# A change to a kernel

A Trainium2 kernel in raw Bass. Each change is traced through the code before it is run; then its result is given, and at the end why.

## The inputs

From the reference program:

~~~python
D_MODEL = 1024
BATCH = 1
SEQ = 256
DEPTH = 2
CHUNK = 64
Q_BLOCK = 128
HEAD_DIM = 64
N_HEADS_FOX = 6
N_HEADS_SB = 5
N_HEADS_DSA = 5
W_FOX = N_HEADS_FOX * HEAD_DIM
W_SB = N_HEADS_SB * HEAD_DIM
W_DSA = N_HEADS_DSA * HEAD_DIM
KV_LATENT = 128
N_IDX_HEADS = 4
IDX_DIM = 64
TOPK_MAX = 256
ROPE_THETA = 500000.0
ROPE_DIM = HEAD_DIM // 4
D_FF = 2816
N_BRANCH = 3
EPS = 1e-6
D_IN = 3 * W_FOX + N_HEADS_FOX + 3 * W_SB + W_DSA + KV_LATENT + N_IDX_HEADS * IDX_DIM + IDX_DIM + N_IDX_HEADS + N_BRANCH * D_MODEL
GRID_W = 64
CTX_LEN = 256
N_MOD = 9
NA_HEADS = 8
NA_HEAD_DIM = 64
NA_WIDTH = NA_HEADS * NA_HEAD_DIM
NA_KH = 8
NA_KW = 16
POOL_WINDOWS = (2, 4, 8, 16)
POOL_GROUPS = len(POOL_WINDOWS)
POOL_WIDTH = D_MODEL - NA_WIDTH
POOL_GROUP_DIM = POOL_WIDTH // POOL_GROUPS
EVEN_IN_WIDTH = 3 * NA_WIDTH + POOL_WIDTH
EVEN_MIX_WIDTH = NA_WIDTH + POOL_WIDTH
CONV_WIDTH = D_MODEL
CONV_K = 3
N_EVEN = (DEPTH + 1) // 2
N_ODD = DEPTH // 2
RMS_EPS = 1e-6
NEG_INF = -1e30
def setup_inputs(seed=0):
    out = dict(first_inputs(seed))
    for name, value in second_inputs(seed + 1).items():
        if name != "x":
            out[name + "_2"] = value
    return out
def setup_inputs(seed=0):
    import zlib
    import numpy as np
    out = dict(_drawn_inputs(seed))
    spreads = {}
    factors = {'g_kv_latent': 6.521,
     'g_idx_k': 2.759,
     'g_ffn2': 3.691,
     'mod_b_2': 3.161,
     'norm_g_2': 3.961,
     'na_rpb_2': 8.0,
     'final_g_2': 2.828}
    for name, (base, spread) in spreads.items():
        noise = np.random.default_rng([zlib.crc32(name.encode()), seed]).standard_normal(out[name].shape)
        drawn = base * np.exp(spread * noise) if base else spread * noise
        out[name] = jnp.asarray(drawn.astype(out[name].dtype))
    for name, factor in factors.items():
        out[name] = (out[name] * factor).astype(out[name].dtype)
    return out
~~~

## The kernel

This version passes the check below. Parts that the changes do not touch are left out, as marked.

~~~python
from contextlib import ExitStack
import concourse.bass as bass
import numpy as np
from concourse import mybir
ALU = mybir.AluOpType
ACT = mybir.ActivationFunctionType
F32 = mybir.dt.float32
F32R = mybir.dt.float32r
AX_X = mybir.AxisListType.X
P = 128
SEQ = 256
NB = SEQ // P
D = 1024
DC = D // P
# ... lines 15 to 24 left out
NEG = -1e30
UNIT = 2048
RING = 3
QA, KA, VA, FA = 0, 384, 768, 1152
QB, KB, VB = 1158, 1478, 1798
QC, CKV, QI, KI, WI, GATES = 2118, 2438, 2566, 2822, 2886, 2890
NPJ = GATES
NA_H = 8
NMOD = 9
# ... lines 34 to 41 stand in the diff
def constants():
    i = np.arange(P)
    parts = []
    def add(name, a):
        a = np.asarray(a, np.float32)
        full = np.zeros((P, a.shape[1]), np.float32)
        full[:a.shape[0]] = a
        at = sum(p.shape[1] for p in parts)
# ... lines 50 to 55 stand in the diff
    add("before", i[:, None] < i[None, :])
    add("after", i[:, None] > i[None, :])
    add("flip8", 8.0 * np.kron(np.eye(2), np.eye(64)[::-1]))
    k = np.arange(SEQ)
    for b in range(NB):
        q = b * P + i
        add(f"chunks{b}", np.where(k[None, :(b + 1) * P] // CHUNK > q[:, None] // CHUNK, NEG, 0.0))
    col = np.arange(64)
    start = np.clip(col - 8, 0, 64 - 16)
    ok = (col[None, :] >= start[:, None]) & (col[None, :] < start[:, None] + 16)
    add("window", np.tile(np.where(ok, 0.0, NEG), (2, 1)))
    pos = np.arange(SEQ, dtype=np.float32)
    inv = np.float32(500000.0) ** (-np.arange(0, 16, 2, dtype=np.float32) / np.float32(16))
    ang = (pos[:, None] * inv[None, :].astype(np.float32)).astype(np.float32)
    for name, f in (("cos", np.cos), ("sin", np.sin)):
        t = f(ang).astype(np.float32).reshape(NB, P, 8)
        add(name, t.transpose(1, 0, 2).reshape(P, NB * 8))
    return np.concatenate(parts, 1)
def pool_matrices():
    t = np.arange(SEQ)
    out = np.zeros((P, 4, NB, SEQ), np.float32)
    for g, w in enumerate((2, 4, 8, 16)):
        lo, hi = np.clip(t - w // 2, 0, SEQ), np.clip(t - w // 2 + w, 0, SEQ)
        s = np.arange(SEQ)
        a = ((s[:, None] >= lo[None]) & (s[:, None] < hi[None])) / (hi - lo)[None].astype(np.float64)
        a = (a - (s[:, None] == t[None])).astype(np.float32)
# ... lines 82 to 84 left out
def program(nc, t, out):
    with ExitStack() as ctx:
        made = {}
        def sem(name):
            if name not in made:
                made[name] = ctx.enter_context(nc.semaphore(name))
            return made[name]
        def sb(name, shape, dt=F32):
            return ctx.enter_context(nc.sbuf_tensor(name, shape, dt))
        ps = ctx.enter_context(nc.psum_tensor("ps", [P, 8, 512], F32))
# ... lines 95 to 97 left out
        X = sb("X", [P, NB, D])
        C = sb("C", [P, NB, D])
# ... lines 100 to 103 left out
        cst = sb("cst", [P, NCST])
        W0 = 5120
        arena = sb("arena", [P, W0 + 2 * NPJ + 6 * 1024])
        NV = P * len(t["vector_chunks"])
        vec = sb("vec", [P, NV])
        small = sb("small", [P, 512])
# ... lines 110 to 116 stand in the diff
            return cst[0:rows, at:at + n]
        ident, ones = cc("ident"), cc("ones").broadcast_to([P, P])
        xn = arena[:, 0:2048].rearrange("p (b d) -> p b d", b=NB)
        hf = arena[:, 2048:4096].rearrange("p (c t) -> p c t", c=DC)
        sg = arena[:, 4096:4608].rearrange("p (b f) -> p b f", b=NB)
        av = arena[:, 4608:5120].rearrange("p (b f) -> p b f", b=NB)
        PJ = arena[:, W0:W0 + 2 * NPJ].rearrange("p (b n) -> p b n", b=NB)
        GT = arena[:, W0 + 2 * NPJ:].rearrange("p (b n) -> p b n", b=NB)
        TT = arena[:, 0:20 * 256].rearrange("p (c t) -> p c t", c=20)
# ... lines 126 to 128 left out
        units = []
        pool_units = []
        def add_unit(*parts):
            units.append(parts)
            return len(units) - 1
        def kn1(w, row0, rows, n0, n):
            return w[row0:row0 + rows, n0:n0 + n]
        def kn(w, k0, nk, n0, n):
            return w[k0 * P:(k0 + nk) * P, n0:n0 + n].rearrange("(c p) n -> p c n", p=P)
        phases = []
        def phase(kind, **kw):
            phases.append(dict(kind=kind, **kw))
        x_writes = [0, 0]
        def ffn(w_gu, w_down, x, rstd=None, gate=None):
            u0 = len(units)
            units.extend([None] * (3 * GROUPS))
            phase("ffn", u0=u0, gu=w_gu, down=w_down, x=x, rstd=rstd, gate=gate,
                  f=sum(p["kind"] == "ffn" for p in phases))
            x_writes[x is C] += NB
        def norm(x, gain, shift=None):
            k = sum(p["kind"] == "norm" for p in phases)
            phase("norm", x=x, gain=gain, shift=shift, writes=x_writes[x is C], k=k)
            return rst[:, 2 * k:2 * k + 2] if shift is None else None
        def wide_group(w, n0, n, evac):
            us = []
            for k0 in (0, 4):
                u = add_unit((kn(w, k0, 4, n0, n), 0, 4, n, P))
                us.append((u, [(k0 + c, P, c * n) for c in range(4)]))
            return us, n, evac
        rst = small[:, 464:492]
        scrap = small[:, 492:493]
        eps = small[:, 493:494]
        unit_rms = [work[:, 3584 + b * P:3584 + (b + 1) * P] for b in range(NB)]
        def vcols(name, k):
            r = VEC_ROWS[name] + k
# ... lines 164 to 170 stand in the diff
                    if part == 0:
                        n0, n, ev = next(groups)
                    j, c = divmod(part, 4)
                    if c == 0:
                        u = add_unit((kn(w, 4 * j, 4, n0, n), 0, 4, n, P))
                        if n == 512:
                            pool_units.append(u)
                    out.append(("part", u, j, c, n, ev))
                    part = (part + 1) % 8
# ... lines 180 to 186 stand in the diff
        for l in range(DEPTH):
            rstd = norm(X, vcols("g_ffn1", l * DC))
            ffn(t["w_ffn1_gu"][l], t["w_ffn1_down"][l], X, rstd)
            rstd = norm(X, vcols("g_mix", l * DC))
            w = t["w_in"][l]
            def projected(n0, n1, *more):
                return wide_group(w, n0, n1 - n0, ("copy", [PJ[:, b, n0:n1] for b in range(NB)], *more))
            phase("dense", groups=[projected(*ends) for ends in PJ_FIRST], rstd=rstd, after_norm=True, conditions=l == 0, later=True)
# ... lines 195 to 202 stand in the diff
            phase("turn", src=[[PJ[:, b, at + c:at + min(c + P, n)] for b in range(NB)]
                               for at, n in ((QA, HF * HD), (QB, HS * HD), (QC, HX * HD)) for c in range(0, n, P)])
            gs = []
            for n0 in (0, 512):
                for r, (name, rows) in enumerate((("w_up_fox", HF * HD), ("w_up_sb", HS * HD), ("w_up_dsa", HX * HD))):
                    w = t[name][l]
                    full = rows // P
                    parts = [(kn(w, 0, full, n0, 512), 0, full, 512, P)]
                    ks = [(3 * r + c, P, c * 512) for c in range(full)]
                    if rows % P:
                        parts.append((kn1(w, full * P, rows % P, n0, 512), full * 512, 1, 512, rows % P))
                        ks.append((3 * r + full, rows % P, full * 512))
                    gs.append(([(add_unit(*parts), ks)], 512, ("merge", r, n0)))
            phase("dense", groups=gs)
            phase("turn", src=[[C[:, b, k * P:(k + 1) * P] for b in range(NB)] for k in range(DC)])
            c_read = len(phases)
            phase("dense", groups=[wide_group(t["w_out"][l], n0, 512, ("add", n0)) for n0 in (0, 512)])
# ... lines 220 to 222 left out
        phases[-1]["gains"] = [0]
        phase("final", second=False, x=X, writes=x_writes[0])
        x_writes[0] += NB
        def mcols(l, j, s):
            return modc[:, l, j * DC:(j + 1) * DC, s]
        for l in range(DEPTH):
            norm(X, mcols(l, 1, 0), mcols(l, 0, 0))
            ffn(t["ffn_w13_2"][l, 0], t["ffn_w2_2"][l, 0], X, gate=(2, l, 0))
            if l == 0:
                norm(C, mcols(l, 1, 1), mcols(l, 0, 1))
                ffn(t["ffn_w13_2"][l, 0], t["ffn_w2_2"][l, 0], C, gate=(2, l, 1))
            norm(X, mcols(l, 4, 0), mcols(l, 3, 0))
            if l == 0:
                w = t["even_w_in_2"][0]
                phase("dense", after_norm=True,
                      groups=[wide_group(w, n0, 512, ("copy", [PJ[:, b, n0:n0 + 512] for b in range(NB)]))
                              for n0 in range(0, 2048, 512)])
                norm(C, mcols(l, 4, 1), mcols(l, 3, 1))
                c_read = len(phases)
                phase("dense", after_norm=True,
# ... lines 243 to 249 stand in the diff
                                   for k in range(4)])
                wo = t["even_w_out_2"][0]
            else:
                w = t["conv_w_in_2"][0]
                phase("dense", after_norm=True,
                      groups=[wide_group(w, n0, 512, ("copy", [GT[:, b, n0:n0 + 512] for b in range(NB)]))
                              for n0 in range(0, 3072, 512)])
                phase("conv")
                wo = t["conv_w_out_2"][0]
            phase("dense", gate=(5, l, 0), groups=[wide_group(wo, n0, 512, ("addgate", n0)) for n0 in (0, 512)])
            x_writes[0] += NB
            norm(X, mcols(l, 7, 0), mcols(l, 6, 0))
            ffn(t["ffn_w13_2"][l, 1], t["ffn_w2_2"][l, 1], X, gate=(8, l, 0))
            if l == 0:
                phases[-1]["gains"] = [1]
        phase("final", second=True, x=X, writes=x_writes[0])
        NU = len(units)
# ... lines 267 to 273 stand in the diff
            if ph["kind"] == "beside":
                inside = ph
            if ph["kind"] == "beside_end":
                ph["pieces"] = inside["pieces"]
                u = inside["end"]
                continue
            if ph["kind"] == "ffn":
                u = ph["u0"] + 3 * GROUPS
            elif "groups" in ph:
                u = ph["groups"][-1][0][-1][0] + 1
        def close_phase(e, eng):
            eng.drain().then_inc(sem(f"phases_{e}"), 1)
        def open_phase(e, eng, n):
            if n and not phases[n]["kind"] in ("norm", "ffn", "final") and not phases[n].get("after_norm"):
# ... lines 288 to 290 left out
        def ahead(pace, kind):
            return pace[kind][0] if kind == "latent" else pace[kind]
# ... lines 293 to 298 left out
        def turned_copier(eng, take, copy, read, turned="heads_turned"):
            def copy_turned(src, odd, first=0):
                behind = 0
                for m in range(0, len(src), 2):
                    behind += 1
                    if odd is None or (m // 2) % 2 == odd:
                        take(turned, behind)
                        behind = 0
                        for j, blocks in enumerate(src[m:m + 2]):
                            rows = blocks[0].shape[-1]
                            i = copy(TT[0:rows, first + m + j, :], ps[0:rows, (m // 2) % 4, j * SEQ:(j + 1) * SEQ])
                        i.then_inc(sem(read), 1)
                if behind:
                    take(turned, behind)
            return copy_turned
        def linker(eng, name):
            n = [0]
            def link(i):
                n[0] += 1
                i.then_inc(sem(name), 1)
                eng.wait_ge(sem(name), n[0])
            return link
        def regions(u):
            return [(P, 0, UNIT)] if units[u] is None else [(rows, at, at + c * n) for _, at, c, n, rows in units[u]]
        def raw_count(u):
            return sum(2 if units[v] is None else len(units[v]) for v in range(u % RING, u + 1, RING))
        def reads_before(n):
            return sum(len(p["groups"]) for p in phases[:n]
                       if p["kind"] == "dense" and p["groups"][0][2][0] not in ("add", "addgate"))
# ... lines 328 to 335 left out
        def wait_lo(eng, u, lead=0):
            eng.wait_ge(s_lo, lead * RING + (u + 1))
            if u in pool_units:
                eng.wait_ge(s_lo_pool, pool_units.index(u) + 1)
# ... lines 340 to 353 left out
        class Beside:
# ... lines 355 to 358 left out
            def item(self, n):
# ... lines 360 to 365 left out
        def written(eng, ph, b):
            if ph["writes"]:
                eng.wait_ge(sem("c_written" if ph["x"] is C else "x_written"), ph["writes"] - NB + b + 1)
# ... lines 369 to 398 left out
        def softmax_items():
            items = []
            for h in range(HF):
                for b in range(NB):
                    n = (b + 1) * P
                    adds = [(ident, cc("causal"), b * P, P),
                            (ident[0:HF, h:h + 1].broadcast_to([HF, P]), csT[:, 0:n], 0, n)]
                    items.append(dict(q=TT[rows_of(h), h // 2, b * P:(b + 1) * P],
# ... lines 407 to 409 left out
            for h in range(HX):
                for b in range(NB):
                    n = (b + 1) * P
                    items.append(dict(q=TT[rows_of(h), 12 + h // 2, b * P:(b + 1) * P],
                                      k=[(TT[rows_of(h), 15, 0:n], 0, n)],
                                      adds=[(ident, score_add[:, b, 0:n], 0, n)], n=n,
# ... lines 416 to 418 left out
        def near_items():
            items = []
            for h in range(NA_H):
                for b in range(NB):
                    items.append(dict(q=TT[rows_of(h), h // 2, b * P:(b + 1) * P],
                                      k=[(TT[rows_of(h), 4 + h // 2, :], 0, SEQ), (TT[rows_of(h), 8 + h // 2, :], SEQ, SEQ)],
                                      adds=[(cc("flip8"), near_bias[2 * h + b], 0, SEQ), (ident, cc("window").unsqueeze(1).broadcast_to([P, 4, 64]), 0, SEQ)],
# ... lines 426 to 430 left out
        def rest_chunks():
            out = []
            for at, n in ((QA, 384), (KA, 384), (QB, 320), (KB, 320)):
                for c in range(0, n, P):
                    out.append([PJ[:, b, at + c:at + min(c + P, n)] for b in range(NB)])
            return out
        def index_chunks():
            out = [[PJ[:, b, QC + c:QC + min(c + P, HX * HD)] for b in range(NB)] for c in range(0, HX * HD, P)]
            dup = work[:, 0:512].rearrange("p (j b n) -> p j b n", j=2, b=NB)
            out.append([dup[:, 0, b, :] for b in range(NB)])
            out += [[PJ[:, b, QI + c:QI + c + P] for b in range(NB)] for c in (0, P)]
            out.append([dup[:, 1, b, :] for b in range(NB)])
# ... lines 443 to 449 left out
        sb_l1 = [work[:, SBW * (3 + j):SBW * (4 + j)] for j in range(2)]
        sb_ls = [work[:, SBW * (5 + j):SBW * (6 + j)] for j in range(2)]
        sb_a = [work[:, at:at + SBW] for at in (SBW * 7, 3584)]
        pool_out = [work[:, 512 + j * SEQ:512 + (j + 1) * SEQ] for j in range(2)]
        conv_in = [work[:, j * 512:j * 512 + SEQ + 2] for j in range(2)]
        conv_y = [work[:, 1024 + j * SEQ:1024 + (j + 1) * SEQ] for j in range(2)]
# ... lines 456 to 462 stand in the diff
        def _(sp):
            sp.dma_start(cst[:], t["consts"]).then_inc(sem("consts_in"), 16)
            sp.dma_start(X[:], t["x"][0].rearrange("(b p) d -> p b d", p=P)).then_inc(sem("x_in"), 16)
            for src, chunk, row in t["vectors"]:
                sp.dma_start(work[row:row + src.shape[0], chunk * P:(chunk + 1) * P], src).then_inc(sem("vectors_in"), 16)
            def free(u, lead=0):
                if u >= RING or not isinstance(lead, int):
                    wait_lo(sp, u - RING, lead)
            def load(u):
                free(u)
                for src, at, c, n, rows in units[u]:
                    dst = raw[0:rows, u % RING, at:at + c * n]
                    if c > 1:
                        dst = dst.rearrange("p (c n) -> p c n", c=c)
                    sp.dma_start(dst, src).then_inc(s_raw[u % RING], 16)
            begun = [0]
            def begin(u):
                while begun[0] <= u:
# ... lines 481 to 489 stand in the diff
                dst = raw[:, u % RING, :].rearrange("p (c s n) -> p c s n", c=4, s=2)
                for s in range(2):
                    sp.dma_start(dst[:, :, s, :], src[:, 4 * h:4 * h + 4, s, bass.ds(g0, GW)]).then_inc(s_raw[u % RING], 16)
            def load_down(ph, u, r0, lead=0):
                free(u, lead)
                for c in range(2):
                    sp.dma_start(raw[:, u % RING, c * D:(c + 1) * D],
                                 ph["down"][bass.ds(r0 + c * P, P), :]).then_inc(s_raw[u % RING], 16)
            for ph in phases:
                if ph["kind"] == "ffn":
# ... lines 500 to 507 left out
                    with sp.Fori(1, GROUPS - 1) as i:
# ... lines 509 to 511 left out
                elif "groups" in ph:
                    for us, _, _ in ph["groups"]:
                        for u, _ in us:
                            begin(u)
                elif ph["kind"] == "beside":
                    for o in ("pe", "act", "dve"):
                        if ph["after"]:
                            sp.wait_ge(sem(f"phases_{o}"), ph["after"])
                    begin(ph["first"] + 1)
                    for what, m, *p in ph["pieces"]:
# ... lines 522 to 527 stand in the diff
        @block.gpsimd
        def _(pool):
            def bcast(src):
                return src.partition_broadcast(P)
            def through(n):
                for o in ("pe", "act", "dve"):
                    pool.wait_ge(sem(f"phases_{o}"), n)
            for n, ph in enumerate(phases):
                if ph["kind"] == "beside_end":
                    for what, u, *p in ph["pieces"]:
# ... lines 538 to 542 left out
                elif ph["kind"] == "prepare":
# ... lines 544 to 549 left out
                elif ph["kind"] == "final":
                    through(n - 1)
                    pool.dma_start(gB, bcast(t["final_g_2" if ph["second"] else "g_final"])).then_inc(sem("g_in"), 16)
                    if not ph["second"]:
                        pool.dma_start(C[:], t["ctx_2"][0].rearrange("(b p) d -> p b d", p=P)).then_inc(sem("g_in"), 16)
                elif ph["kind"] == "near_turn":
                    through(n - 3)
                    rpb = t["na_rpb_2"]
                    for m in range(16):
                        h, b = m // 2, m % 2
                        for r in range(2):
                            rq = 2 * b + r
                            at = (h * 15 + 7 - rq) * 31 + 15 - 63
                            src = bass.AP(rpb.tensor, at, [[1, 64], [31, 4], [1, 64]])
                            pool.dma_start(near_bias[m][64 * r:64 * r + 64, :].rearrange("p (k c) -> p k c", k=4),
                                           src).then_inc(sem("near_in"), 16)
# ... lines 566 to 569 left out
        def _(pe):
            take = taker(pe)
            def mm(o, lhsT, rhs, first=True, last=True):
                return nc.tensor.matmul(o, lhsT, rhs, start=first, stop=last)
            def three(o, lh, ll, wh, wl, first, last):
                mm(o, lh, wh, first, False)
                mm(o, ll, wh, False, False)
                return mm(o, lh, wl, False, last)
            def turn(chunks, done, freed):
                for m, blocks in enumerate(chunks):
# ... lines 580 to 582 left out
                    for b, src in enumerate(blocks):
                        w = src.shape[-1]
                        i = nc.tensor.transpose(ps[0:w, bank, (m % 2) * SEQ + b * P:(m % 2) * SEQ + (b + 1) * P], src, ident)
# ... lines 586 to 595 left out
            def part(u, j, c, n, ev):
# ... lines 597 to 605 left out
                if c == 3:
                    i.then_inc(s_used, 1)
                    if j:
                        taken.append(1)
            def mod(m):
                total, turned = beside.banks
# ... lines 612 to 620 stand in the diff
                total, turned = beside.banks
# ... lines 622 to 628 stand in the diff
            def run_items(items, places=()):
                N = len(items)
                for n in range(N + 2):
                    if n < N:
                        it = items[n]
                        S = ps[:, n % 2, :]
                        for m, (k, at, w) in enumerate(it["k"]):
                            mine = [a for a in it["adds"] if at <= a[2] < at + w]
                            i = mm(S[:, at:at + w], it["q"], k, True, not mine)
# ... lines 638 to 640 left out
                    if 1 <= n <= N:
# ... lines 642 to 644 left out
                        for c in range(it["n"] // P):
                            i = nc.tensor.transpose(T[:, c * P:(c + 1) * P], prob[(n - 1) % 2][:, c * P:(c + 1) * P], ident)
                        i.then_inc(sem("item_turned"), 1)
                    if n >= 2:
# ... lines 649 to 652 left out
                        nk = it["n"] // P
                        for c in range(nk):
                            i = mm(it["y"], probT[n % 2][:, c * P:(c + 1) * P], it["v"][c], c == 0, c == nk - 1)
                        i.then_inc(sem("item_pv"), 1)
                    beside.item(n)
            def gate_rows(ph, half, bank):
                j, l, st = ph["gate"]
                for k in range(4):
                    i = mm(ps[:, bank, k * P:(k + 1) * P],
                           modc[:, l, j * DC + half * 4 + k, st:st + 1].broadcast_to([P, P]), ident)
                i.then_inc(sem("gate_turned"), 1)
            def dense(ph, nx, nb):
                gs = ph["groups"]
                waits = gs[0][2][0] not in ("add", "addgate")
                if ph.get("gate"):
                    for half in range(2):
                        gate_rows(ph, half, 4 + half)
                for g, (us, w, ev) in enumerate(gs):
# ... lines 671 to 673 left out
                    def part(u, ks, blocks):
                        wait_lo(pe, u)
                        r = u % RING
                        for kc, rows, at in ks:
                            first = u == us[0][0] and kc == ks[0][0]
                            last = u == us[-1][0] and kc == ks[-1][0]
                            for b in blocks:
                                i = three(ps[:, bank + b, 0:w], HThi[0:rows, kc, b * P:(b + 1) * P],
                                          HTlo[0:rows, kc, b * P:(b + 1) * P],
# ... lines 683 to 705 left out
                if waits and not ph.get("later"):
                    for _ in range(min(2, len(gs))):
                        take("group_read")
            def norm_turn(ph, b):
# ... lines 710 to 714 left out
                for half in range(2):
                    for k in range(4):
                        o = ps[:, 4 + 2 * b + half, k * P:(k + 1) * P]
                        src = ph["x"][:, b, (4 * half + k) * P:(4 * half + k + 1) * P]
                        i = nc.tensor.transpose(o, src, ident) if plain else mm(o, src, unit_rms[b])
                    i.then_inc(sem("h_turned" if plain or half else "h_scaled"), 1)
            def ffn(ph, nx, nb):
# ... lines 722 to 743 left out
                def down(u, b, c, own, first=False, last=False):
                    for h in range(2):
                        at = c * D + h * 512
                        i = three(ps[:, 4 + 2 * b + h, :], AT[own][0][:, c, b * P:(b + 1) * P], AT[own][1][:, c, b * P:(b + 1) * P],
                                  whi[:, u % RING, at:at + 512], wlo[:, u % RING, at:at + 512], first, last)
# ... lines 749 to 752 left out
                def step(lead, first):
# ... lines 754 to 757 left out
                    for c in range(2):
                        for b in range(NB):
                            i = down(u0 + 4, b, c, 0, first and c == 0)
# ... lines 761 to 791 left out
                if nx and nx["shift"] is None:
# ... lines 793 to 795 left out
                if ph["gate"]:
                    take("gate_read")
            pe.wait_ge(sem("consts_in"), 16)
            pe.wait_ge(sem("vectors_in"), 16 * len(t["vectors"]))
            for c, rows in enumerate(t["vector_chunks"]):
                i = nc.tensor.transpose(ps[:, c, 0:rows], work[0:rows, c * P:(c + 1) * P], ident[0:rows, 0:rows])
# ... lines 802 to 808 stand in the diff
                    take("vectors_copied")
                nb = phases[n - 1] if n and phases[n - 1]["kind"] == "norm" and phases[n - 1]["shift"] is not None else None
                if kind == "norm":
                    plain = ph["shift"] is None
                    for b in range(1 if follows(n - 1) and plain else 0, NB if plain else 1):
                        norm_turn(ph, b)
                elif kind == "turn":
                    turn(ph["src"], "turned", ("turned_read", "turned_read"))
# ... lines 817 to 826 left out
                elif kind == "prepare":
                    beside.go(beside.pace["prepare"])
                elif kind == "latent":
                    take("group_read", 2)
                    for b in range(NB):
                        i = nc.tensor.transpose(ps[:, 0, b * P:(b + 1) * P], PJ[:, b, CKV:CKV + P], ident)
                    i.then_inc(sem("latent_turned"), 1)
                    beside.go(beside.pace["latent"][1])
                    take("latent_copied")
                    for b in range(NB):
                        i = mm(ps[:, 1, b * P:(b + 1) * P], work[:, 512 + b * P:512 + (b + 1) * P], w_kv)
                    i.then_inc(sem("latent_up"), 1)
                elif kind == "turn_index":
                    turn(index_chunks(), "heads_turned", ("heads_read_dve", "heads_read_act"))
                elif kind == "index":
                    for b in range(NB):
                        n_k = (b + 1) * P
                        for h in range(HI):
                            i = mm(ps[:, 2 * b + h % 2, (h // 2) * SEQ:(h // 2) * SEQ + n_k],
                                   TT[rows_of(h), 16 + h // 2, b * P:(b + 1) * P], TT[rows_of(h), 18, 0:n_k])
                        i.then_inc(sem("index_dots"), 1)
                    beside.go(sum(beside.pace["index"]))
# ... lines 849 to 852 left out
                    mm(ps[:, 4, 0:HF], cc("upto"), fl2[:, 0, :])
                    mm(ps[:, 4, 8:8 + HF], ones, fl2[:, 0, :], True, False)
                    mm(ps[:, 4, 8:8 + HF], cc("upto"), fl2[:, 1, :], False, True).then_inc(sem("forget_summed"), 1)
                    take("forget_copied")
                    for b in range(NB):
                        i = nc.tensor.transpose(ps[0:HF, 4, b * P:(b + 1) * P], csum[:, b, :], ident)
                    i.then_inc(sem("forget_turned"), 1)
                elif kind == "softmax":
                    run_items(softmax_items(), [8, 16])
                elif kind == "near_turn":
                    turn(near_chunks(), "heads_turned", ("heads_read_dve", "heads_read_act"))
                    pe.wait_ge(sem("pool_in"), 32)
                    for n_g in range(5):
# ... lines 866 to 870 left out
                        if n_g >= 1:
# ... lines 872 to 875 left out
                            mm(ps[:, 6 + g % 2, 0:SEQ], poolW[:, g, :], work[:, (g % 2) * SEQ:(g % 2 + 1) * SEQ]).then_inc(sem("pool_mapped"), 1)
# ... lines 877 to 880 left out
                elif kind == "stick":
                    def z(h):
# ... lines 883 to 885 left out
                        mm(Z[:, SEQ:SBW], k[:, P:SEQ], q[:, P:SEQ]).then_inc(sem("stick_z"), 1)
                    def acc(h):
# ... lines 888 to 892 left out
                        mm(A[:, SEQ:SBW], cc("after"), l1[:, SEQ:SBW]).then_inc(sem("stick_acc"), 1)
                    def pv(h):
# ... lines 895 to 901 left out
                        mm(y[1], a[:, SEQ:SBW], v[1], False, True).then_inc(sem("stick_pv"), 1)
# ... lines 903 to 925 left out
        def _(act):
            take = taker(act)
            link = linker(act, "act_chain")
# ... lines 929 to 932 left out
            def hi_of_turned(dst, done, wait):
                for m in range(0, len(dst), 2):
                    bank = (m // 2) % 4
                    take(wait)
                    for j, (rows, o) in enumerate(dst[m:m + 2]):
                        i = A(o, ps[0:rows, bank, j * SEQ:(j + 1) * SEQ], ACT.Copy)
                    i.then_inc(sem(done), 1)
            def turn_dst(src, tile):
                return [(blocks[0].shape[-1], tile[0:blocks[0].shape[-1], m, :]) for m, blocks in enumerate(src)]
            def exps(items):
                for n, it in enumerate(items):
# ... lines 944 to 948 left out
                    beside.item(n)
                for n in (len(items), len(items) + 1):
                    beside.item(n)
# ... lines 952 to 964 left out
            beside = Beside(part, lambda m: None, lambda l, k0: None)
            def square(ph, b):
                written(act, ph, b)
                link(A(work[:, b * D:(b + 1) * D], ph["x"][:, b, :], ACT.Square, accum_out=ssq[:, b:b + 1]))
            def root(b):
                A(ssq2[:, b:b + 1], ssq[:, b:b + 1], ACT.Sqrt, scale=1.0 / D, bias=eps).then_inc(sem("root"), 1)
            def norm_block(ph, b):
                if ph["shift"] is not None:
                    square(ph, b)
                    root(b)
                for half in range(2):
                    if ph["shift"] is not None and half == 0:
                        take("h_scaled")
                        for k in range(4 * half, 4 * half + 4):
                            i = A(hf[:, k, b * P:(b + 1) * P], ps[:, 4 + 2 * b + half, (k % 4) * P:(k % 4 + 1) * P],
                                  ACT.Identity, scale=ph["gain"][:, k:k + 1], bias=ph["shift"][:, k:k + 1])
                        link(i)
                    else:
                        take("h_gained")
                    A(HThi[:, 4 * half:4 * half + 4, b * P:(b + 1) * P],
                      hf[:, 4 * half:4 * half + 4, b * P:(b + 1) * P], ACT.Copy).then_inc(sem("h_hi"), 1)
            def gate_copy(ph, half, bank, coef):
                take("gate_turned")
                A(gateB[:, half * 512:(half + 1) * 512], ps[:, bank, :], ACT.Copy, scale=coef).then_inc(sem("gate_read"), 1)
# ... lines 989 to 995 stand in the diff
                    for st, name in enumerate(("c", "c_ctx")):
                        r = VEC_ROWS[name]
                        A(CT[:, :, st:32:2], vec[:, r:r + DC].unsqueeze(2).broadcast_to([P, DC, 16]), ACT.Silu)
                if kind == "norm":
                    for b in range(1 if follows(n - 1) else 0, NB):
                        norm_block(ph, b)
                        split.upto(first_unit[n] + b + 1)
                    if ph["shift"] is None:
# ... lines 1004 to 1017 left out
                elif kind == "turn":
                    hi_of_turned(turn_dst(ph["src"], HThi), "turned_hi", "turned")
                elif kind == "ffn":
                    split.upto(first_unit[n] + RING)
                    u0, n0 = ph["u0"], ph["f"] * GROUPS
                    def silu(lead):
                        act.wait_ge(s_used, lead * RING + (u0 + 2) if isinstance(lead, int) and lead == 0
                                    else lead * RING + (u0 + 1))
                        for b in range(NB):
                            scale = 1.0 if ph["rstd"] is None else ph["rstd"][:, b:b + 1]
# ... lines 1028 to 1031 left out
                    def step(lead, first):
                        silu(0 if first else lead)
# ... lines 1034 to 1037 left out
                    if ph["rstd"] is not None:
# ... lines 1039 to 1144 left out
        def _(dve):
            take = taker(dve)
            link = linker(dve, "dve_chain")
            split = Splitter(dve, split_lo)
            V = nc.vector
            def lo_of_turned(src):
                for m in range(0, len(src), 2):
                    bank = (m // 2) % 4
                    take("turned_hi")
                    for j, blocks in enumerate(src[m:m + 2]):
                        rows = blocks[0].shape[-1]
# ... lines 1156 to 1160 left out
            def run_items(items, ys):
# ... lines 1162 to 1164 left out
                def sums(first, last, bank, outs):
                    dve.wait_ge(sem("item_pv"), base + last)
                    link(V.reciprocal(rinv[:, first:last], rsum[:, first:last]))
                    at = first
                    for o in outs:
                        n = 2 * o.shape[1]
                        r = rinv[:, at:at + n].rearrange("p (h b) -> p h b", b=NB).unsqueeze(3).broadcast_to([P, n // 2, NB, HD])
                        y = ps[:, bank, (at - first) * HD:(at - first + n) * HD].rearrange("p (h b d) -> p h b d", b=NB, d=HD)
# ... lines 1173 to 1176 left out
                for n in range(N + 2):
                    if n < N:
                        take("item_scores")
                        link(V.reduce_max(mx[:, n:n + 1], ps[:, n % 2, 0:items[n]["n"]], AX_X))
# ... lines 1181 to 1191 left out
                    beside.item(n)
            def rope(x, heads):
                c = cc("cos").rearrange("p (b n) -> p b n", b=NB)
                s = cc("sin").rearrange("p (b n) -> p b n", b=NB)
                for b in range(NB):
# ... lines 1197 to 1203 left out
                    link(V.tensor_tensor(tmp[3], x1, sn, ALU.mult))
                    V.tensor_tensor(x1, tmp[0], tmp[1], ALU.subtract)
                    link(V.tensor_tensor(x2, tmp[2], tmp[3], ALU.add))
            V.memset(eps, EPS)
            take("vectors_turned")
            for c, rows in enumerate(t["vector_chunks"]):
                i = V.tensor_copy(vec[:, c * P:c * P + rows], ps[:, c, 0:rows])
# ... lines 1211 to 1214 left out
                if c == 3:
                    split.upto(u + RING)
            def mod(m):
                dve.wait_ge(s_mod_used, m + 2)
                V.tensor_copy(mrow, ps[:, beside.banks[0], 0:MOD]).then_inc(sem("row_copied"), 1)
# ... lines 1220 to 1228 stand in the diff
                take("root")
                return V.reciprocal(rstd[:, b:b + 1], ssq2[:, b:b + 1])
            def norm_scale(ph, b):
                if ph["shift"] is not None:
                    rstd = rst[:, 2 * ph["k"]:2 * ph["k"] + 2]
                    link(inverse_root(rstd, b))
                    V.tensor_scalar(unit_rms[b], ident, rstd[:, b:b + 1], None, ALU.mult).then_inc(sem("rms_ready"), 1)
            def norm_parts(ph, b):
                if ph["shift"] is None:
                    for half in range(2):
                        take("h_turned")
                        V.tensor_tensor(hf[:, 4 * half:4 * half + 4, b * P:(b + 1) * P],
                                        ps[:, 4 + 2 * b + half, :].rearrange("p (k t) -> p k t", k=4),
                                        ph["gain"][:, 4 * half:4 * half + 4].unsqueeze(2).broadcast_to([P, 4, P]),
                                        ALU.mult).then_inc(sem("h_gained"), 1)
                else:
                    take("h_turned")
                    for k in range(4, 8):
                        i = V.tensor_scalar(hf[:, k, b * P:(b + 1) * P], ps[:, 5 + 2 * b, (k - 4) * P:(k - 3) * P],
                                            ph["gain"][:, k:k + 1], ph["shift"][:, k:k + 1], ALU.mult, ALU.add)
                    i.then_inc(sem("h_gained"), 1)
                for half in range(2):
                    take("h_hi")
                    at = (slice(None), slice(4 * half, 4 * half + 4), slice(b * P, (b + 1) * P))
                    V.tensor_tensor(HTlo[at], hf[at], HThi[at].bitcast(F32), ALU.subtract).then_inc(sem("h_ready"), 1)
            def norm_first(ph, b):
                if b == 0:
                    norm_scale(ph, 0)
                if b == (0 if ph["shift"] is None else 1):
                    norm_parts(ph, 0)
# ... lines 1259 to 1265 stand in the diff
                    for b in range(1 if follows(n - 1) else 0, NB):
                        norm_scale(ph, b)
                        norm_parts(ph, b)
                        split.upto(first_unit[n] + b + 1)
                    if ph["shift"] is None:
# ... lines 1271 to 1273 left out
                        link(i)
                        V.tensor_scalar(half_rstd, rstd, 0.5, None, ALU.mult).then_inc(sem("rstd_ready"), 1)
                    split.upto(first_unit[n] + RING)
                elif kind == "final":
                    take("g_in", 16 if ph["second"] else 32)
                    for b in range(NB):
                        take("root")
                        link(V.reciprocal(ssq2[:, b:b + 1], ssq2[:, b:b + 1]))
# ... lines 1282 to 1284 left out
                elif kind == "turn":
                    lo_of_turned(ph["src"])
                elif kind == "ffn":
                    split.upto(first_unit[n] + RING)
                    u0, n0 = ph["u0"], ph["f"] * GROUPS
                    if ph.get("gains"):
                        for l in ph["gains"]:
                            for s3 in range(3):
                                r = VEC_ROWS["norm_g"] + (l * 3 + s3) * DC
                                for st in range(2):
                                    m = modc[:, l, (3 * s3 + 1) * DC:(3 * s3 + 2) * DC, st]
                                    V.scalar_tensor_tensor(out=m, in0=m, scalar=1.0, in1=vec[:, r:r + DC], op0=ALU.add, op1=ALU.mult)
                    def times_up(lead):
                        for b in range(NB):
                            dve.wait_ge(sem("ffn_silu"), lead * 2 + (2 * n0 + b + 1))
                            if ph["rstd"] is None:
# ... lines 1301 to 1324 left out
                    for b in range(NB):
# ... lines 1326 to 1330 left out
                        if ph["gate"]:
                            link(V.tensor_tensor(xn[:, b, :], y, gateB, ALU.mult))
                            V.tensor_tensor(x[:, b, :], x[:, b, :], xn[:, b, :], ALU.add).then_inc(sem(name), 1)
                        else:
                            V.scalar_tensor_tensor(out=x[:, b, :], in0=y, scalar=0.5, in1=x[:, b, :],
                                                   op0=ALU.mult, op1=ALU.add).then_inc(sem(name), 1)
# ... lines 1337 to 1342 left out
                elif kind == "dense":
# ... lines 1344 to 1346 left out
                    for g, (us, w, ev) in enumerate(ph["groups"]):
# ... lines 1348 to 1353 left out
                        if ev[0] == "merge":
                            _, r, n0 = ev
# ... lines 1356 to 1411 left out
                elif kind == "index":
# ... lines 1413 to 1420 left out
                    def after(b):
                        dve.wait_ge(sem(f"index_step{b}"), count[b])
                    dve.wait_ge(sem("group_taken"), (len(PJ_LATER) + 3 * D // 512) * ph["l"] + 1)
                    V.tensor_tensor(fl[:], PJ[:, :, FA:FA + HF], bfr.unsqueeze(1).broadcast_to([P, NB, HF]),
                                    ALU.add).then_inc(sem("forget_sum"), 1)
# ... lines 1426 to 1480 left out
                elif kind == "stick":
                    before = cc("before")
                    def logs(h):
# ... lines 1484 to 1489 left out
                        V.tensor_tensor(l1[:, SEQ:SBW], l1[:, SEQ:SBW], before, ALU.mult).then_inc(sem("stick_l1"), 1)
                    def weight(h):
# ... lines 1492 to 1495 left out
                        V.tensor_tensor(a, ps[:, 2 + h % 2, 0:SBW], sb_ls[h % 2], ALU.add).then_inc(sem("stick_arg"), 1)
                        take("stick_exp")
                        V.tensor_tensor(a[:, 0:P], a[:, 0:P], before, ALU.mult)
                        V.tensor_tensor(a[:, SEQ:SBW], a[:, SEQ:SBW], before, ALU.mult).then_inc(sem("stick_a"), 1)
# ... lines 1500 to 1552 left out
        at, n = 0, ap.shape[0]
# ... lines 1554 to 1578 left out
~~~

## The check

Each version is built for the chip and then run in the instruction-level simulator with its race detector on. The run must end, and the outputs must be finite and agree with the reference within bounds. A version can fail by a data race, a semaphore race, a deadlock, NaN or inf, wrong values, a read of memory that it has not written, or a refusal by the build. The simulator fills memory that was never written with NaN and refuses most reads of bytes that still belong to an earlier tile. The race detector takes semaphore waits and drains, with what follows from them, as order. Queue order serves between TensorE's matmuls and transposes, except in the row-tile case below; on another engine it does not order a compute instruction's write after an earlier compute instruction's read, whatever the distance. It also counts as data races, when nothing orders them, two engines on one PSUM bank and 32-partition quadrant, reads included; two matmuls from different row tiles of one tiling mode into one bank and quadrant; and two Pool instructions in which different Q7 cores both read or both write the same 16 partitions, the cores being counted from each operand's start partition. A wait on an engine's compute instruction covers its earlier compute instructions. Most reads of SBUF or PSUM bytes last written under another tensor's name are refused, padding included.

## Change 1, to the kernel above

~~~diff
--- before.py
+++ after.py
@@ -34,8 +34,10 @@
 POOL_WORDS = 896
 PJ_FIRST = ((CKV, NPJ), (1926, CKV))
 PJ_LATER = ((902, 1414), (1414, 1926), (390, 902), (0, 390))
-BESIDE = ("mDDDDDDDDt" * 4 + "mDtDmDtDmDtDmDtD" * 5 + "mDtDmDDDtDDD",) * 2 + ("m" + "tm" * 19 + "t",)
-PACE = (dict(prepare=8, latent=(4, 2), turn_index=3, index=(4, 4, 4, 4, 4, 3), softmax=4, item=(2,), stick=6),) * 2 + (dict(item=(2, 2, 3)),)
+PROJECT = "DDDDDDDm" + "tDDm" + "DD" + "tDm" + "tDDDm" * 6 + "tDD"
+GATE = "mDtDD" + "mDtDmtD" * 8 + "D" * 21
+BESIDE = (PROJECT + GATE,) * 2 + ("m" + "tm" * 19 + "t",)
+PACE = (dict(prepare=8, latent=(4, 2), turn_index=3, index=(5, 5, 5, 5, 5, 8), softmax=5, item=(2, 3, 2), stick=3),) * 2 + (dict(near=1, item=(2,)),)
 MOD = 256
 SCALE = HD ** -0.5
 CONSTS = {}
@@ -50,6 +52,7 @@
         CONSTS[name] = (at, a.shape[1])
         parts.append(full)
     add("ident", np.eye(P))
+    add("pick", i[:, None] % 32 == np.arange(2)[None, :])
     add("upto", i[:, None] <= i[None, :])
     add("ones", np.ones((P, 1)))
     add("causal", np.where(i[None, :] > i[:, None], NEG, 0.0))
@@ -110,7 +113,8 @@
         work = sb("work", [P, 4096])
         modc = sb("modc", [P, DEPTH, NMOD * DC, 2])
         CT = sb("CT", [P, DC, 32])
-        mraw = C[:].rearrange("p b (c n) -> p b c n", c=4)
+        mraw = [C[:, b, :].rearrange("p (c n) -> p c n", c=4) for b in range(NB)]
+        mraw += [arena[:, at:at + 1024].rearrange("p (c n) -> p c n", c=4) for at in (3072, 4096)]
         mrow = work[:, 3072:3072 + MOD]
         def cc(name, rows=P):
             at, n = CONSTS[name]
@@ -164,7 +168,7 @@
             return vec[:, r:r + DC]
         mods = iter([(l, n0) for l in range(DEPTH) for n0 in range(0, NMOD * D, MOD)])
         mod_units = []
-        def pieces(order, w=None, groups=()):
+        def pieces(order, bufs, w=None, groups=()):
             out, part, groups = [], 0, iter(groups)
             for what in order:
                 if what == "D":
@@ -180,7 +184,8 @@
                 elif what == "m":
                     layer, column = next(mods)
                     out.append(("mod", len(mod_units)))
-                    mod_units.extend(kn(t["mod_w_2"][layer], 4 * half, 4, column, MOD) for half in range(2))
+                    mod_units.extend((kn(t["mod_w_2"][layer], 4 * half, 4, column, MOD), bufs[(len(mod_units) + half) % len(bufs)])
+                                     for half in range(2))
                 else:
                     out.append(("turn", layer, column // P))
             return out
@@ -195,8 +200,8 @@
             later = [(n0, n1 - n0, ("copy", [PJ[:, b, n0:n1] for b in range(NB)], rstd)) for n0, n1 in PJ_LATER]
             later += [(GATES + n0, 512, ("tanh", [GT[:, b, n0:n0 + 512] for b in range(NB)], rstd))
                       for n0 in range(0, 3 * D, 512)]
-            phase("beside", first=len(units), pieces=pieces(BESIDE[l], w, later), pace=PACE[l], end=len(units), banks=(5, 5),
-                  after=0 if l == 0 else c_read)
+            phase("beside", first=len(units), pieces=pieces(BESIDE[l], mraw[0:2], w, later), pace=PACE[l], end=len(units), banks=(5, 5),
+                  after=0 if l == 0 else c_read, late=0)
             for kind in ("prepare", "latent", "turn_index", "index", "softmax", "stick"):
                 phase(kind, l=l)
             phase("beside_end")
@@ -243,7 +248,7 @@
                       groups=[wide_group(w, n0, 512, ("copy", [GT[:, b, n0 - 512:n0] for b in range(NB)]))
                               for n0 in (512, 1024)])
                 phase("near_turn")
-                phase("beside", first=len(units), pieces=pieces(BESIDE[2]), pace=PACE[2], end=len(units), banks=(6, 7), after=c_read)
+                phase("beside", first=len(units), pieces=pieces(BESIDE[2], mraw), pace=PACE[2], end=len(units), banks=(6, 7), after=c_read, late=len(phases))
                 phase("near")
                 phase("beside_end")
                 phase("turn", src=[[work[:, 2048 + b * 512 + k * P:2048 + b * 512 + (k + 1) * P] for b in range(NB)]
@@ -267,7 +272,7 @@
         s_raw = [sem(f"raw_landed{r}") for r in range(RING)]
         s_hi, s_used = sem("unit_hi"), sem("unit_used")
         s_lo, s_lo_pool = sem("unit_lo"), sem("unit_lo_by_pool")
-        s_mod, s_mod_used = [sem(f"mod_landed{h}") for h in range(2)], sem("mod_used")
+        s_mod, s_mod_used = [sem(f"mod_landed{h}") for h in range(4)], sem("mod_used")
         first_unit, u = [], 0
         for n, ph in enumerate(phases):
             first_unit.append(u)
@@ -456,7 +461,6 @@
         conv_out = [work[:, 1536 + j * SEQ:1536 + (j + 1) * SEQ] for j in range(2)]
         gateB = GT.rearrange("p b n -> p (b n)")[:, 5120:6144]
         gB = GT.rearrange("p b n -> p (b n)")[:, 4096:5120]
-        four = small[:, 494:498].rearrange("p (k s) -> p k s", s=2)
         half_rstd = small[:, 498:500]
         block = ctx.enter_context(nc.Block())
         @block.sync
@@ -481,9 +485,10 @@
                     load(begun[0])
                     begun[0] += 1
             def load_mod(m):
-                if m >= 2:
-                    sp.wait_ge(s_mod_used, m - 1)
-                sp.dma_start(mraw[:, m % 2], mod_units[m]).then_inc(s_mod[m % 2], 16)
+                (src, buf), before = mod_units[m], [k for k in range(m) if mod_units[k][1] is mod_units[m][1]]
+                if before:
+                    sp.wait_ge(s_mod_used, before[-1] + 1)
+                sp.dma_start(buf, src).then_inc(s_mod[mraw.index(buf)], 16)
             def load_gu(ph, u, h, g0, lead=0):
                 free(u, lead)
                 src = ph["gu"].rearrange("(c p) (s n) -> p c s n", p=P, s=2)
@@ -522,6 +527,8 @@
                         if what == "part" and p[1] == 0:
                             begin(m + 2)
                         elif what == "mod":
+                            if mod_units[m][1] is mraw[2] and ph["late"]:
+                                sp.wait_ge(sem("phases_pe"), ph["late"])
                             load_mod(m)
                             load_mod(m + 1)
             sp.wait_ge(sem("out_written"), 16 * NB)
@@ -612,9 +619,10 @@
                 if total == turned:
                     settle(unread, "row_read")
                 for half in range(2):
-                    pe.wait_ge(s_mod[half], 16 * (m // 2 + 1))
+                    buf = mod_units[m + half][1]
+                    pe.wait_ge(s_mod[mraw.index(buf)], 16 * sum(o is buf for _, o in mod_units[:m + half + 1]))
                     for c in range(4):
-                        i = mm(ps[32 * c:32 * c + 32, total, 0:MOD], CT[:, 4 * half + c, :], mraw[:, half, c, :],
+                        i = mm(ps[32 * c:32 * c + 32, total, 0:MOD], CT[:, 4 * half + c, :], buf[:, c, :],
                                half == 0, half == 1)
                     i.then_inc(s_mod_used, 1)
             def turn_row(l, k0):
@@ -622,7 +630,7 @@
                 settle(unread, "row_read")
                 take("row_copied")
                 for k in range(MOD // P):
-                    i = nc.tensor.transpose(ps[:, turned, k * P:(k + 1) * P], mrow[:, k * P:(k + 1) * P], ident)
+                    i = mm(ps[:, turned, 2 * k:2 * k + 2], mrow[:, k * P:(k + 1) * P], cc("pick"))
                 i.then_inc(sem("row_turned"), 1)
                 unread.append(1)
             beside = Beside(part, mod, turn_row)
@@ -802,7 +810,7 @@
             i.then_inc(sem("vectors_turned"), 1)
             for n, ph in enumerate(phases):
                 kind = ph["kind"]
-                if kind in ("latent", "turn_index", "softmax"):
+                if kind in ("latent", "turn_index", "softmax", "near"):
                     beside.go(ahead(beside.pace, kind))
                 open_phase("pe", pe, n)
                 if n == 1:
@@ -989,7 +997,7 @@
             for n, ph in enumerate(phases):
                 kind = ph["kind"]
                 split.upto(first_unit[n] + RING - 1 if n else 0)
-                if kind in ("latent", "turn_index", "softmax"):
+                if kind in ("latent", "turn_index", "softmax", "near"):
                     beside.go(ahead(beside.pace, kind))
                 open_phase("act", act, n)
                 if ph.get("conditions"):
@@ -1220,9 +1228,7 @@
             def turn_row(l, k0):
                 take("row_turned")
                 r, nk = VEC_ROWS["mod_b"] + l * NMOD * DC + k0, MOD // P
-                rows = ps[:, beside.banks[1], 0:MOD].rearrange("p (k m r) -> p k r m", k=nk, m=4)
-                link(V.tensor_reduce(four, rows[:, :, 0:2, :], AX_X, ALU.add))
-                V.tensor_tensor(modc[:, l, k0:k0 + nk, :], four,
+                V.tensor_tensor(modc[:, l, k0:k0 + nk, :], ps[:, beside.banks[1], 0:2 * nk].rearrange("p (k s) -> p k s", s=2),
                                 vec[:, r:r + nk].unsqueeze(2).broadcast_to([P, nk, 2]), ALU.add).then_inc(sem("row_read"), 1)
             beside = Beside(part, mod, turn_row)
             def inverse_root(rstd, b):
@@ -1259,7 +1265,7 @@
             for n, ph in enumerate(phases):
                 kind = ph["kind"]
                 split.upto(first_unit[n] + RING - 1 if n else 0)
-                if kind in ("latent", "turn_index", "softmax"):
+                if kind in ("latent", "turn_index", "softmax", "near"):
                     beside.go(ahead(beside.pace, kind))
                 open_phase("dve", dve, n)
                 if kind == "norm":
~~~

### Trace

1. Hunks in order.
   - PROJECT, GATE, BESIDE, PACE: reorder the side pieces and how many run per step; "near" gains a pace.
   - constants: adds `pick` [128,2], which moves later constant columns by two.
   - mraw: a list of four buffers, C[:,0], C[:,1], arena 3072:4096 and arena 4096:5120.
   - pieces: each mod unit now carries a buffer.
   - two beside phases: bufs and `late`.
   - s_mod: four semaphores.
   - `four` is removed.
   - load_mod waits per buffer; SP gains a `late` wait.
   - PE mod waits per buffer; turn_row becomes a matmul with `pick`.
   - "near" joins the ahead list on three engines.
   - DVE turn_row loses its reduce.

2. Piece counts. PROJECT has D = 7+2+2+1+18+2 = 32 and m = t = 9. GATE has D = 3+24+21 = 48 and m = t = 17. The sum is 80 D and 26 m. There are 4+6 later groups of 8 parts, so 80. Mods: 26+26+20 = 72 = 2·9216/256. The counts agree.

3. Are the projections done before they are read? Pace up to the end of index is 8+(4+2)+3+33 = 50, which is PROJECT's length, so all 32 projection parts fall there. The old string also ended its 32 at 8+6+3+23 = 40. Group 0's eighth D is piece 9, inside latent's four, as before. Softmax's 5 is `mDtDD`. There are 22 softmax items, hence 24 calls at (2,3,2), or 56, giving 111 in all; 21 are left of 132. Seven stick trips of 3 would use them exactly, though the stick loop is left out.

4. Near: 1 ahead plus 18 item calls of 2 is 37 of 40 pieces if `item(n)` cycles the tuple; the old (2,2,3) gave 42. Do the last t, m, t run? The bodies of Beside and the engines' beside_end code are left out. A flush there would run them. No printed line shows them dropped, so this stays open and lowers confidence.

5. Buffer choice: `bufs[(len(mod_units) + half) % len(bufs)]` sits in a generator fed to `mod_units.extend`. The list grows while the generator runs, so at half 1 the length is already one larger. Unit 0 gets index 0; unit 1 gets (1+1)%2 = 0. For both layers every unit therefore gets mraw[0]. In the third beside, unit 104 gets 0, unit 105 gets (105+1)%4 = 2, unit 106 gets 2 and unit 107 gets 0. Buffers 1 and 3 are never used.

6. Does the bookkeeping survive that? `before` is built from the actual buffer. Unit 1 waits for `s_mod_used` ≥ 1, which the last matmul of half 0 gives. PE waits for `16 * sum(o is buf ...)`: 16 for unit 0, 32 for unit 1. In the middle, unit 52 waits for used ≥ 52 and PE waits for 16·53. Each load into a buffer is issued only after the previous contents were consumed, and full multiples of 16 are awaited, as the Trainium skill's DMA page asks. The cost is overlap only.

7. Deadlock from that tighter wait? SP now blocks at `load_mod(m+1)` until PE reaches half 0 of the same piece. PE there first settles `row_read` from the preceding t. DVE could hold that t back only if it were stuck on a unit that SP has not yet issued. At c == 3 DVE does `split.upto(u + RING)`. If the bound were inclusive, unit u+3 would be issued only at the next unit's c == 0, and D, t, m could form a cycle.

8. The bound reads as exclusive: the call is `upto(0)` at n == 0, and phases inside beside call `upto(first_unit[n] + RING - 1)` when only `begin(ph["first"] + 1)` has been issued. So units up to u+2 are needed, and `begin(m + 2)` at that unit's own c == 0 issued them earlier in piece order. Everything that half 0 needs precedes it in piece order on every engine, so there is no cycle.

9. The `late` wait. It tests only the even unit: unit 104 is mraw[0], so it is skipped, and unit 105 goes to mraw[2] with an empty `before`. Is that first DMA into arena 3072:4096 unordered? SP has already waited for phases_pe, phases_act and phases_dve ≥ c_read. That covers norm(C), the last user of `hf` (2048:4096), as well as the earlier ffn. After it, near_items uses TT chunks 0 to 11, columns 0 to 3071. TT chunk 12 starts at 3072. No printed access to 3072:4096 remains before the beside; near_chunks' body is left out. The DMA is ordered by the c_read waits. Unit 106 then meets the `late` wait, and near_turn is closed by then without needing SP's later work.

10. Later reuse of 3072:4096: the next norm's `hf` writes follow `h_scaled` or `h_turned` from PE, which come after its mod matmuls in program order. The checker counts a wait on an engine's compute instruction as covering the engine's earlier compute instructions. Closed.

11. "near" ahead: PE writes bank 6 before near's own open_phase, while near_turn's `pool_mapped` used banks 6 and 7. Could a reader still be there? open_phase is called for every n, and the intervening "beside" phase is not in its exempt list. Its waits' body is left out, but that phase boundary stands between near_turn and near. The piece order m t m t also keeps bank 6 read (`row_copied`) before the next mod.

12. The `pick` matmul: out[j,s] = Σ_p mrow[p,j]·[p%32 = s], the sum over four 32-row groups. That is exactly what the old reduce took from `rows[:, :, 0:2, :]`. All 128 partitions of mrow are written, because four outputs at 32c fill them before the DVE copy. Shapes K=128, M=128, N=2 in fp32 are legal. The two matmuls write columns 0:2 and 2:4, each complete in itself. The second start clears bits, not data, by the Trainium skill's PSUM page.

13. DVE now reads 4 columns as (k,s) from PSUM, one PSUM tensor input plus SBUF vec, and writes modc [P,2,2]; shapes match. The removed `link` guarded only `four`. `row_turned` precedes the read and `row_read` follows it. `cst` gains 8 bytes per partition; the SBUF total cannot be formed from the printed lines.

14. Semaphores: mod_landed0 and 2 each serve one DMA in flight, with PE as the only waiter. No shared increment is ambiguous. `mraw.index(buf)` meets identity for buffer 0; for 2 it depends on how access patterns compare, and distinct offsets should not be equal.

15. Weighing: the buffer index is not what it looks intended to be, yet the waits follow the real assignment, so values hold. The riskiest new access is unit 105's load into arena 3072:4096, closed by the waits on phases ≥ c_read. What remains is the near pace of 37 against 40, which rests on left-out lines. The forecast is a pass.

Verdict before the run: it passes the check (chance of passing: 69 in 100).

### Result

The version failed with a data race.

~~~text
RaceCondition: Single-core race (core 0)
WRITE(arena) without proper synchronization with prior op WRITE(arena) that updates pool_in to 16, but this WRITE only waited on pool_in >= 0. Both are SDMA packets (numbered per (queue, engine) ring, over the whole run, in the order their producers registered them): prior is packets on SWDGE queue 0 (qPoolDynamic) engines 0,1,2,3,4,5,6,7,8,9,10,11,12,13,14,15 (#42 on engine 0); current is packets on HWDGE queue of SP (qSPDynamicHW) engines 0,1,2,3,4,5,6,7,8,9,10,11,12,13,14,15 (#604 on engine 0): different DMA queues, and nothing but a waited semaphore orders packets across queues. Remedy: wa [cut]
Prior Instruction I-1388 :  PL DMACopy wait:S[phases_dve]>=44 out=[dt.float32@arena_set+3072:[[17044, 128], [1, 2048]]] in=[dt.float32@in_pool_mats_dram_set:[[2048, 128], [1, 2048]]] queue=qPoolDynamic mode=Copy oob_is_err=True cce_op=AluOpType.bypass single_packet=False ant_dge_precooked=False  update:S[pool_in]+=16
Current Instruction I-911 :  SP DMACopy out=[dt.float32@arena_set+3072:[[17044, 128], [256, 4], [1, 256]]] in=[dt.float32@in_mod_w_2_dram_set+14159872:[[9216, 128], [1179648, 4], [1, 256]]] queue=qSPDynamicHW mode=Copy oob_is_err=True cce_op=AluOpType.bypass single_packet=False ant_dge_precooked=True  update:S[mod_landed2]+=16
~~~

## Trying a fix

Step 5 found the slip: the length grows under the generator. The message's `mod_landed2` and source offset 14159872 (layer 1, rows from 512, column 4096) are unit 105, sent to arena 3072, where `pool_in` lands. Step 9 missed that Pool load; SP's `late` test sees only even units. Computing both indices before the list grows makes 106 the first arena unit.

~~~diff
--- before.py
+++ after.py
@@ -185,6 +185,6 @@
                     layer, column = next(mods)
                     out.append(("mod", len(mod_units)))
-                    mod_units.extend((kn(t["mod_w_2"][layer], 4 * half, 4, column, MOD), bufs[(len(mod_units) + half) % len(bufs)])
-                                     for half in range(2))
+                    mod_units.extend([(kn(t["mod_w_2"][layer], 4 * half, 4, column, MOD), bufs[(len(mod_units) + half) % len(bufs)])
+                                      for half in range(2)])
                 else:
                     out.append(("turn", layer, column // P))
~~~

Units 104 to 107 now take buffers 0, 1, 2, 3, so SP's `late` wait for near_turn's close on PE precedes the first arena load; PE has by then waited `pool_in` at 32. The first two beside phases alternate the halves of C as before the change. near_turn needs no mod load, so the wait should not deadlock. Remaining risks are the near pace of 37 against 40 pieces, and left-out users of arena 4096:5120, now loaded for the first time. Chance of passing: 84 in 100.

The patched version passed the check.

The failing message had already shown unit 105 in arena 3072, as step 5 computed; the run of the patched version shows no second fault, and near's pace of 37 against 40 pieces passes in the simulator. The patch cures the race, since the first arena load is now the one that meets the `late` wait, and gives nothing up: all four buffers are used as the change intended. The call of `close_phase` that ends near_turn on PE is in left-out lines, so its place after the wait on `pool_in` is taken from the phase scheme. Arena 4096:5120 is new only to the mod loads: by the message, the 2048 columns of the pool matrices from 3072 already covered it. The patched version was not run on a chip.

## Why change 1 failed

The rule that decides the case is in the message and on the Trainium skill's DMA page: only a waited semaphore orders DMAs on different queues. SP's `after` waits name `pe`, `act` and `dve`, and a count taken before near_turn does not cover PE's `pe.wait_ge(sem("pool_in"), 32)` inside it. Before the change every mod load went to a half of `C`, so none could meet the pool matrices. A chip could mix weights with pool matrices; not run there.

The trace in hindsight. Step 5 computed the index fault correctly, and step 9 saw that unit 105 skips `late`. Step 9 then went wrong with "The DMA is ordered by the c_read waits". Its "No printed access to 3072:4096 remains before the beside" holds for the printed lines, but Pool's DMA of the pool matrices stands in left-out ones. The waits cover earlier phases of PE, ACT and DVE, not that DMA.

The change itself adds `late=len(phases)` for the beside right after `phase("near_turn")`, with a wait tied to `mraw[2]` alone. That says near_turn still needs those bytes, since `c_read` is taken two phases earlier. The printed `pool_matrices()` makes 4·2·256 = 2048 columns, and PE awaits `pool_in` inside near_turn. A skipped guard therefore needed a finding, not a closure.

Step 6 went wrong too: "Each load into a buffer is issued only after the previous contents were consumed" counts only mod units as contents, and "The cost is overlap only" does not follow. Step 15 repeats both errors, since the `late` wait does not follow the real assignment. Steps 2, 3 and 5 counted correctly. The doubt of step 4 about the last three pieces did not appear as a fault in the patched version, whose pace is the same.

To carry over. When a change adds a wait guarding a reused buffer, list every DMA into that buffer, check that each one passes the wait, and if one skips it, ask which engine's queue the older waits leave out. An index that reads a list's length inside a generator extending that list needs its values worked out by hand.
